# A change to a kernel

A Trainium2 kernel in raw Bass. Each change is traced through the code before it is run; then its result is given, and at the end why.

## The inputs

From the reference program:

~~~python
D_MODEL = 1024
BATCH = 1
SEQ = 512
DEPTH = 2
DEC_BATCH = 8
DEC_SEQ = 1
PAST_LEN = 4096
PAGE_SIZE = 128
GDN_HEADS = D_MODEL // 128
GDN_DK = 128
GDN_DV = 128
GDN_DIM = GDN_HEADS * GDN_DK
CONV_W = 4
GDN_CHUNK = 64
GDN_IN = 4 * GDN_DIM + 2 * GDN_HEADS
MLA_HEADS = D_MODEL // 128
Q_LORA = D_MODEL // 2
KV_LORA = D_MODEL // 4
NOPE_DIM = 128
ROPE_DIM = 64
QK_DIM = NOPE_DIM + ROPE_DIM
V_DIM = 128
MLA_IN = Q_LORA + KV_LORA + ROPE_DIM
ROPE_THETA = 10000.0
ATTN_BLOCK = 128
SOFTMAX_SCALE = QK_DIM ** -0.5
PEER_HEADS = 8
N_KEYS = 128
N_EXPERTS = N_KEYS * N_KEYS
PEER_TOPK = 16
PEER_QDIM = 256
PEER_HALF = PEER_QDIM // 2
PEER_BLOCK = 128
EPS = 1e-6
N_GDN = (DEPTH + 1) // 2
N_MLA = DEPTH // 2
kernel_name = 'hybrid_gdn_mla_peer_step'
~~~

The reference program's inputs, by name, type and shape:

~~~text
x_prompt: float32 [1, 512, 1024]
x_sample: float32 [8, 1, 1024]
cache_latent: float32 [1, 320, 128, 256]
cache_krope: float32 [1, 320, 128, 64]
cache_kscale: float32 [1, 320, 128, 8]
page_table: int32 [8, 32]
state_ssm: float32 [1, 8, 8, 128, 128]
state_conv: float32 [1, 8, 3, 3072]
norm_mix: float32 [2, 1024]
norm_ffn: float32 [2, 1024]
gdn_w_in: float32 [1, 1024, 4112]
gdn_conv_w: float32 [1, 4, 3072]
gdn_a_log: float32 [1, 8]
gdn_dt_bias: float32 [1, 8]
gdn_out_norm: float32 [1, 128]
gdn_w_out: float32 [1, 1024, 1024]
mla_w_in: float32 [1, 1024, 832]
mla_cq_norm: float32 [1, 512]
mla_ckv_norm: float32 [1, 256]
mla_w_uq: float32 [1, 512, 1536]
mla_q_norm: float32 [1, 192]
mla_k_norm: float32 [1, 192]
mla_w_uk: float32 [1, 256, 8, 128]
mla_w_uv: float32 [1, 256, 8, 128]
mla_w_out: float32 [1, 1024, 1024]
peer_w_q: float32 [2, 1024, 2048]
peer_sub_keys: float32 [2, 8, 2, 128, 128]
peer_u: float32 [2, 16384, 1024]
peer_v: float32 [2, 16384, 1024]
~~~

## The kernel

This version passes the check below. Parts that the changes do not touch are left out, as marked.

~~~python
from contextlib import ExitStack
import concourse.bass as bass
from concourse import mybir
ALU = mybir.AluOpType
ACT = mybir.ActivationFunctionType
AX = mybir.AxisListType
F32 = mybir.dt.float32
U32 = mybir.dt.uint32
ds = bass.ds
P = 128
D = 1024
KD = D // P
SEQ = 512
NT = SEQ // P
NS = 8
ROWS = SEQ + NS
H = 8
HD = 128
# ... lines 19 to 21 left out
QL, KL, RD = 512, 256, 64
QK = HD + RD
MIN = QL + KL + RD
PAST = 4096
PAGE = 128
PER = PAST // P
# ... lines 28 to 30 left out
EPS = 1e-6
# ... lines 32 to 34 left out
C_ID, C_ONE, C_UP, C_STRICT, C_NEG, C_LEVEL = 0, 1, 2, 3, 4, 5
LEVELS = 7
N_CONST = C_LEVEL + LEVELS
def after(eng, *waits):
    for sem, value in waits:
        if not isinstance(value, int) or value > 0:
            eng.wait_ge(sem, value)
# ... lines 42 to 48 left out
class Core:
    def __init__(self, nc, ctx, ins, outs):
        self.nc, self.ctx, self.i, self.o = nc, ctx, ins, outs
# ... lines 52 to 56 left out
        self.const = self.sbuf(ctx, "const", [P, N_CONST, P])
# ... lines 58 to 60 left out
    def sbuf(self, ctx, name, shape, dtype=F32):
        self.n += 1
        return ctx.enter_context(self.nc.sbuf_tensor(f"{name}_{self.n}", shape, dtype))
    def psum(self, ctx, name, shape):
        self.n += 1
        return ctx.enter_context(self.nc.psum_tensor(f"{name}_{self.n}", shape, F32))
class Marks:
    def __init__(self, core, prefix, **per):
        self.core, self.per = core, per
        self.sems = {n: core.nc.alloc_semaphore(f"{prefix}_{n}_{core.phase}") for n in per}
        core.phase += 1
    def __getitem__(self, name):
        return self.sems[name]
    def at(self, name, i, k):
        return self.sems[name], i * self.per[name] + k
    def __enter__(self):
        return self
    def __exit__(self, *error):
        if error[0] is None:
            self.core.nc.clear_and_free_semaphores(list(self.sems.values()))
            self.core.nc.all_engine_barrier()
def rows_of(core, t):
    return (core.x[:, t, :], P) if t < NT else (core.xs[:, :], NS)
def norm(core, gain, xn, xns, xnT):
    nc = core.nc
    T = NT + 1
    with Marks(core, "norm", gain=16, sum=T, root=T, inv=2 * T, row=T, turned=2 * T, copied=T, copied2=T) as s, ExitStack() as ctx:
        g = core.sbuf(ctx, "gain", [P, D])
        junk = core.sbuf(ctx, "junk", [P, D])
        stat = core.sbuf(ctx, "stat", [P, 3, NT + 1])
        bank = [core.psum(ctx, "turn", [P, 4, P]) for _ in range(4)]
        def normed(t):
# ... lines 93 to 119 left out
                        dve.tensor_scalar(stat[:n, 1, t:t + 1], stat[:n, 0, t:t + 1], 1.0 / D, EPS, ALU.mult, ALU.add).then_inc(s["inv"], 1)
# ... lines 121 to 125 left out
                        dve.scalar_tensor_tensor(normed(t), x, stat[:n, 2, t:t + 1], g[:n, :], ALU.mult, ALU.mult).then_inc(s["row"], 1)
# ... lines 127 to 148 left out
def gdn_in(core, xnT, oT, F, Fs, taps, cols, srep, gout):
# ... lines 150 to 155 left out
    B = 3
# ... lines 157 to 160 left out
    with Marks(core, "gdn", **{f"landed{w}": 16 for w in range(W)}, first=16, small=32, made=1, raw=1, sraw=1, kept=1, conved=1, silu=1,
# ... lines 162 to 164 left out
        small, made, raw, sraw, kept, conved, silu, sconv, stored, bas, bac, zero = (
# ... lines 166 to 175 left out
        inv = core.sbuf(ctx, "inv", [P, B, SEQ])
# ... lines 177 to 187 left out
        psum = few[:, P:].rearrange("p (k n) -> p k n", k=3)
        sums = [core.psum(ctx, "sums", [P, SEQ]) for _ in range(B)]
        with nc.Block() as block:
# ... lines 191 to 211 left out
            def _(pe):
# ... lines 213 to 227 left out
                for n in range(LOOPED, NC):
# ... lines 229 to 233 left out
                    if n == 27:
                        pe.wait_ge(s["step"], 8)
                        rows = g[:, 0:NT, :].rearrange("p t h -> p (t h)")
# ... lines 237 to 259 left out
                    dve.scalar_tensor_tensor(chan(j), chan(j), HD ** -0.5 if j < H else 1.0, inv[:, j % B, :], ALU.mult, ALU.mult).then_inc(s["normed"], 1)
# ... lines 261 to 379 left out
def gdn_seq(core, oT, F, Fs, cols, srep, gout, os):
# ... lines 381 to 396 left out
    with Marks(core, "seq", rowed=4, summed=2, diff=4, decay=4, masks=4, made=2, signed=2,
# ... lines 398 to 408 left out
        T, U, Y = two("T"), two("U"), two("Y")
# ... lines 410 to 418 left out
        at = s.at
# ... lines 420 to 424 left out
        def packed(bank, t=None):
# ... lines 426 to 432 left out
        with nc.Block() as block:
# ... lines 434 to 492 left out
            def _(pe):
# ... lines 494 to 501 left out
                def turn(out, src):
                    for t in range(NT):
                        last = pe.transpose(out[:, t, :], src[:, t, :], core.ident)
                    return last
# ... lines 506 to 750 left out
        last = dve.tensor_tensor(k.hit[:, p, :, :], wide(k.tabf[:, p, :]),
                                 counting[:n, :].rearrange("p (o b) -> p o b", o=1).to_broadcast([n, TOPK, TOPK]), ALU.is_equal)
        (then if p else step)(last)
    for p in range(2):
        last = dve.tensor_tensor(k.hit[:, p, :, :], k.hit[:, p, :, :], k.sif[:, p:p + 1, :].to_broadcast([n, TOPK, TOPK]), ALU.mult)
# ... lines 756 to 759 left out
def peer(core, layer, oT, os, w_out):
# ... lines 761 to 763 left out
    T = NT + 1
    weight, keys, uv = (core.i[f"{n}{layer}"] for n in ("w_peer", "keys", "uv"))
    with Marks(core, "peer", o_w0=16, o_w1=16, gain=16, o_made=2, o_added=2, square=1, mean=1, root=1, inverse=1, row=1, turned=2, copied=1, copied2=1,
# ... lines 767 to 770 left out
        at = s.at
# ... lines 772 to 776 left out
        xn = core.sbuf(ctx, "xn", [P, NT, D])
        xns = core.sbuf(ctx, "xns", [NS, D])
        xnT = core.sbuf(ctx, "xnT", [P, KD, ROWS])
        stat = core.sbuf(ctx, "stat", [P, 3, T])
# ... lines 781 to 789 left out
        junk, gain = (core.sbuf(ctx, name, [P, D])[:, :] for name in ("junk", "gain"))
# ... lines 791 to 806 left out
        def normed(t):
# ... lines 808 to 815 left out
        with nc.Block() as block:
# ... lines 817 to 852 left out
            def _(act):
# ... lines 854 to 862 left out
                for t in range(T):
# ... lines 864 to 874 left out
                    if t == 1:
                        for p in range(2):
                            after(act, (s["q_first"], 2))
                            act.activation(q[:, p, 0:P], pT[:, p, :], ACT.Copy).then_inc(s["first_out"], 1)
                for p in range(2):
                    queries(0, p, P)
                def head(h, first, last):
                    for t in range(NT):
                        u, a = NT * h + t, t % 2
                        for c in range(TOPK):
# ... lines 885 to 887 left out
                            act.activation(hgg[a][:, c:c + 1], hg[a][:, c:c + 1], ACT.Copy, scale=gate[a][:, c:c + 1]).then_inc(s["factor"], 1)
# ... lines 889 to 891 left out
                            act.activation(diag[:, c % RING, :], core.ident, ACT.Copy, scale=hgg[a][:, c:c + 1]).then_inc(s["diag"], 1)
                            if c == WEIGH_C and not (last and t == NT - 1):
                                weigh(u + 1)
                            if c == WEIGH_C and t == 2:
                                after(act, at("stop", h, TOP_LOW), at("sgate", h, 0))
                                act.activation(ks.e[:, :], ks.tv[:, :], ACT.Exp, bias=ks.low[:, 0:1], accum_out=ks.z[:, 0:1]).then_inc(s["sexped"], 1)
# ... lines 898 to 905 left out
            def _(dve):
                def weighed(v, b):
                    after(dve, at("exped", v, 1))
                    dve.reciprocal(k.z[:, 1:2], k.z[:, 0:1]).then_inc(s["gate"], 1)
# ... lines 910 to 915 left out
                def sums(t):
                    x, n = rows_of(core, t)
                    for e in range(2):
                        xe = x[:, HALF * e:HALF * e + HALF]
                        dve.wait_ge(s["o_made"], 2 * t + e + 1)
                        dve.tensor_tensor(xe, po[t % 2][:n, HALF * e:HALF * e + HALF], xe, ALU.add).then_inc(s["o_added"], 1)
                def norm_of(t):
                    x, n = rows_of(core, t)
                    dve.wait_ge(s["square"], t + 1)
                    dve.tensor_scalar(stat[:n, 1, t:t + 1], stat[:n, 0, t:t + 1], 1.0 / D, EPS, ALU.mult, ALU.add).then_inc(s["mean"], 1)
                    dve.wait_ge(s["root"], t + 1)
                    dve.reciprocal(stat[:n, 2, t:t + 1], stat[:n, 1, t:t + 1]).then_inc(s["inverse"], 1)
                    dve.wait_ge(s["inverse"], t + 1)
                    dve.scalar_tensor_tensor(normed(t), x, stat[:n, 2, t:t + 1], gain[:n, :], ALU.mult, ALU.mult).then_inc(s["row"], 1)
                def second(t):
                    n = rows_of(core, t)[1]
                    dve.wait_ge(s["turned"], 2 * t + 2)
                    dve.tensor_copy(xnT[:, 4:8, P * t:P * t + n], turned_bank(1)[:, :, :n]).then_inc(s["copied2"], 1)
                dve.wait_ge(s["gain"], 16)
# ... lines 935 to 946 left out
                def add(u, t):
                    after(dve, at("pv", u, TOPK))
                    dve.tensor_tensor(core.x[:, t, :], po[t % 2][:, :], core.x[:, t, :], ALU.add).then_inc(s["added"], 1)
                def head(h, first, last):
                    for t in range(NT):
                        u, a = NT * h + t, t % 2
                        more = not (last and t == NT - 1)
                        for c in range(TOPK):
                            after(dve, at(f"landed{c % RING}", u, 16 * (c // RING + 1)))
                            dve.scalar_tensor_tensor(ring[:, c % RING, 0:D], ring[:, c % RING, 0:D], 1.0, xn[:, t, :],
                                                     ALU.mult, ALU.mult, accum_out=hs[a][:, c:c + 1]).then_inc(s["dot"], 1)
# ... lines 958 to 976 left out
                            if c == 13 and t == 2:
                                after(dve, at("sexped", h, 1))
                                dve.reciprocal(ks.z[:, 1:2], ks.z[:, 0:1]).then_inc(s["sgate"], 1)
# ... lines 980 to 982 left out
                for b in range(NS):
                    dve.wait_ge(s["rowed"], b + 1)
                    dve.wait_ge(s[f"landed{b}"], 32 * UNITS + 16)
                    dve.scalar_tensor_tensor(ring[:, b, 0:D], ring[:, b, 0:D], 1.0, row_of(b), ALU.mult, ALU.mult,
                                             accum_out=shs[:, 0, b:b + 1]).then_inc(s["sdot"], 1)
# ... lines 988 to 994 left out
                dve.tensor_tensor(sac[:, :, 0:NS], same[:, :, :], shs[:, 2, :].rearrange("p (b o) -> p b o", o=1).to_broadcast([P, NS, NS]), ALU.mult).then_inc(s["sact"], 1)
# ... lines 996 to 999 left out
                dve.tensor_tensor(core.xs[:, :], svals[:, :], core.xs[:, :], ALU.add).then_inc(s["sadded"], 1)
            @block.tensor
            def _(pe):
                def queries(h, p, k0, k1, start=0):
# ... lines 1004 to 1008 left out
                    if k1 == KD:
                        last.then_inc(s["q_made"], 1)
# ... lines 1011 to 1020 left out
                def project(t):
# ... lines 1022 to 1024 left out
                    for e in range(2):
                        if t == 0:
                            pe.wait_ge(s[f"o_w{e}"], 32)
                        for k in range(KD):
                            rows = oT[:, k, P * t:P * t + P] if t < NT else os[:, k * NS:k * NS + NS]
                            last = pe.matmul(po[t % 2][:n, HALF * e:HALF * e + HALF], rows, wo[:, k, HALF * e:HALF * e + HALF], start=k == 0, stop=k == KD - 1)
                        last.then_inc(s["o_made"], 1)
                def turn(t):
                    n = rows_of(core, t)[1]
                    pe.wait_ge(s["row"], t + 1)
                    if t:
                        pe.wait_ge(s["copied"], t)
                        pe.wait_ge(s["copied2"], t)
                    for k in range(KD):
                        last = pe.transpose(turned_bank(k // 4)[:, k % 4, :n], normed(t)[:, P * k:P * k + P], core.const[:n, C_ID, :n])
                        if k % 4 == 3:
                            last.then_inc(s["turned"], 1)
# ... lines 1042 to 1056 left out
                pe.wait_ge(s["copied"], T)
                pe.wait_ge(s["copied2"], T)
                for p in range(2):
                    queries(0, p, 0, KD, P)
                def head(h, first, last_head):
                    for t in range(NT):
# ... lines 1063 to 1069 left out
                        if last_head and t == NT - 1:
                            pe.wait_ge(s["sgate"], 2 * H)
                            pe.transpose(pT[:, 0, 0:NS], sidx[:, :], core.const[:NS, C_ID, 0:NS])
                            pe.transpose(pT[:, 1, 0:NS], sgate[:, :], core.const[:NS, C_ID, 0:NS]).then_inc(s["flip"], 1)
                        for c in range(TOPK):
# ... lines 1075 to 1079 left out
                            if last_head and t == NT - 1 and c == 12:
                                pe.wait_ge(s["added"], UNITS - 1)
                                pe.wait_ge(s["q_out"], 4 * H)
# ... lines 1083 to 1089 left out
                            if t == 1 and c % 4 == 3 and not last_head:
                                queries(h + 1, 0, c // 2 - 1, c // 2 + 1)
                            if t == 2 and 3 <= c < 11 and not last_head:
                                queries(h + 1, 1, c - 3, c - 2)
                turns(pe, head)
                for b in range(2, NS):
                    pe.wait_ge(s["sdot"], b - 1)
                    sample_row(b)
                pe.wait_ge(s["sact"], 2)
                pe.wait_ge(s["added"], UNITS)
                for b in range(NS):
                    for j in range(4):
                        last = pe.matmul(po[1][32 * j:32 * j + 32, 0:QUARTER], sac[:, b, :], ring[:, b, D + QUARTER * j:D + QUARTER * j + QUARTER], start=b == 0, stop=b == NS - 1)
                last.then_inc(s["spv"], 1)
SCALE = QK ** -0.5
def turned_by(x, cos, sin, t1, t2, rope):
    def half(a, j):
        return a[:, :, j:j + 1, :]
    return [lambda dve: dve.tensor_tensor(t1, x, cos, ALU.mult),
# ... lines 1109 to 1122 stand in the diff
        st = core.sbuf(ctx, "st", [P, T, 3, 2])
        cq = core.sbuf(ctx, "cq", [P, 2, QL])
        t1 = core.sbuf(ctx, "t1", [P, T, RD])
        t2 = core.sbuf(ctx, "t2", [P, T, RD])
        pq = [core.psum(ctx, "pq", [P, QL]) for _ in range(2)]
# ... lines 1128 to 1136 stand in the diff
                sp.dma_start(gq[:, :], core.i["g_cq"].to_broadcast([P, QL])).then_inc(s["gain"], 16)
# ... lines 1138 to 1155 stand in the diff
                            pe.matmul(pq[t % 2][:n, :], xnT[:, k, P * t:P * t + n], w[:, k, 0:QL], start=k == 0, stop=k == KD - 1)
                        after(pe, (s["w_k"], 16))
# ... lines 1158 to 1163 stand in the diff
                        after(pe, at("normed", u, 2), at("rope", u, 4), at("copied", u, 0))
                        eye = core.const[:n, C_ID, :n]
                        for j in range(4):
                            pe.transpose(pt[:, j, :n], cq[:n, u % 2, P * j:P * j + P], eye)
                        for j in range(2):
                            last = pe.transpose(pu[:, j, :n], lat[:n, u, P * j:P * j + P], eye)
                        if u == NT:
                            last = pe.transpose(pu[:RD, 2, :n], kr[:n, u, :], eye)
# ... lines 1172 to 1177 stand in the diff
                        after(act, at("proj", t, 1))
                        if t:
                            after(act, at("square", t, 0))
                        act.activation(junk[:n, 0:QL], pq[t % 2][:n, :], ACT.Square, accum_out=st[:n, t, 0, 0:1]).then_inc(s["square"], 1)
                        act.activation(junk[:n, QL:], pk[t % 2][:n, 0:KL], ACT.Square, accum_out=st[:n, t, 0, 1:2]).then_inc(s["square"], 1)
                        after(act, at("mean", t, 1))
                        act.activation(st[:n, t, 1, :], st[:n, t, 1, :], ACT.Sqrt).then_inc(s["root"], 1)
                    if t:
                        u = t - 1
                        n = P if u < NT else NS
                        after(act, at("turned", u, 1))
                        act.activation(cqT[:, :, P * u:P * u + n], pt[:, :, :n], ACT.Copy).then_inc(s["copied"], 1)
                        act.activation(ckvT[:, :, P * u:P * u + n], pu[:, 0:2, :n], ACT.Copy).then_inc(s["copied"], 1)
                        act.activation(krTs[:, :], pu[:RD, 2, 0:NS] if u == NT else core.const[:RD, C_ID, 0:NS], ACT.Copy).then_inc(s["copied"], 1)
                        if u < NT:
# ... lines 1193 to 1198 stand in the diff
                    after(dve, at("square", t, 2))
                    dve.tensor_scalar(st[:n, t, 1, 0:1], st[:n, t, 0, 0:1], 1.0 / QL, EPS, ALU.mult, ALU.add)
                    dve.tensor_scalar(st[:n, t, 1, 1:2], st[:n, t, 0, 1:2], 1.0 / KL, EPS, ALU.mult, ALU.add).then_inc(s["mean"], 1)
                    after(dve, at("root", t, 1))
                    dve.reciprocal(st[:n, t, 2, :], st[:n, t, 1, :]).then_inc(s["inv"], 1)
                    after(dve, at("inv", t, 1), at("turned", t - 1, 0))
                    dve.scalar_tensor_tensor(cq[:n, t % 2, :], pq[t % 2][:n, :], st[:n, t, 2, 0:1], gq[:n, :], ALU.mult, ALU.mult).then_inc(s["normed"], 1)
                    dve.scalar_tensor_tensor(lat[:n, t, :], pk[t % 2][:n, 0:KL], st[:n, t, 2, 1:2], gk[:n, :], ALU.mult, ALU.mult).then_inc(s["normed"], 1)
                    def four(a):
                        return a.rearrange("p (o j c) -> p o j c", o=1, j=2)
                    ops = turned_by(four(pk[t % 2][:n, KL:]), four(cos[:n, t, :]), four(sin[:n, t, :]), four(t1[:n, t, :]), four(t2[:n, t, :]), four(kr[:n, t, :]))
                    for j, op in enumerate(ops):
# ... lines 1211 to 1226 stand in the diff
        t2 = core.sbuf(ctx, "t2", [P, H, RD])
        krs = core.sbuf(ctx, "krs", [P, T])
        junk = core.sbuf(ctx, "junk", [P, RD])
        st = core.sbuf(ctx, "st", [P, 6, H])
        pq = core.psum(ctx, "pq", [P, QW])
        pk = core.psum(ctx, "pk", [P, H, HD])
        pv = core.psum(ctx, "pv", [P, H, HD])
# ... lines 1234 to 1248 stand in the diff
                    n = P if t < NT else NS
                    def project(out, k_count, xT, w, width):
                        for c in range(0, width, SEQ):
                            for k in range(k_count):
# ... lines 1253 to 1263 stand in the diff
                for t in range(T):
                    n = P if t < NT else NS
                    if t < NT:
                        after(act, at("v_made", t, 1))
                        act.activation(v[:n, t, :, :], pv[:n, :, :], ACT.Copy).then_inc(s["v_out"], 1)
                    after(act, at("k_made", t, 1), at("stat", t, 0), at("k_square", t, 0))
                    act.activation(sqk[:n, :, :], pk[:n, :, :], ACT.Square).then_inc(s["k_square"], 1)
                    act.activation(junk[:n, :], kr[:n, t, :], ACT.Square, accum_out=krs[:n, t:t + 1]).then_inc(s["k_square"], 1)
                    after(act, at("stat", t, 3))
                    act.activation(st[:n, 0, :], st[:n, 1, :], ACT.Sqrt).then_inc(s["root"], 1)
                    after(act, at("q_made", t, 1))
                    act.activation(q[:n, t, :, :], pq[:n, :].rearrange("p (h d) -> p h d", h=H), ACT.Copy).then_inc(s["q_out"], 1)
                    after(act, at("rope", t, 4))
                    act.activation(sq[:n, :, :], q[:n, t, :, :], ACT.Square).then_inc(s["q_square"], 1)
                    after(act, at("stat", t, 10))
# ... lines 1279 to 1285 stand in the diff
                    def wide(a, width):
                        return a.rearrange("p (h o) -> p h o", o=1).to_broadcast([n, H, width])
                    after(dve, at("k_square", t, 2))
                    dve.tensor_reduce(st[:n, 0, :], sqk[:n, :, :], AX.X, ALU.add).then_inc(s["stat"], 1)
                    after(dve, at("stat", t, 1))
                    dve.tensor_scalar(st[:n, 1, :], st[:n, 0, :], krs[:n, t:t + 1], 1.0 / QK, ALU.add, ALU.mult).then_inc(s["stat"], 1)
                    after(dve, at("stat", t, 2))
                    dve.tensor_scalar(st[:n, 1, :], st[:n, 1, :], EPS, None, ALU.add).then_inc(s["stat"], 1)
                    after(dve, at("root", t, 1))
                    dve.reciprocal(ksc[:n, t, :], st[:n, 0, :]).then_inc(s["stat"], 1)
                    after(dve, at("stat", t, 4))
                    dve.tensor_tensor(st[:n, 2, :], ksc[:n, t, :], ksc[:n, t, :], ALU.mult).then_inc(s["stat"], 1)
                    after(dve, at("stat", t, 5))
                    dve.tensor_tensor(st[:n, 2, :], st[:n, 2, :], st[:n, 1, :], ALU.mult).then_inc(s["stat"], 1)
                    after(dve, at("stat", t, 6))
                    dve.tensor_scalar(st[:n, 2, :], st[:n, 2, :], -0.5, 1.5, ALU.mult, ALU.add).then_inc(s["stat"], 1)
                    after(dve, at("stat", t, 7))
                    dve.tensor_tensor(ksc[:n, t, :], ksc[:n, t, :], st[:n, 2, :], ALU.mult).then_inc(s["stat"], 1)
                    after(dve, at("stat", t, 8))
                    dve.tensor_scalar(st[:n, 2, :], ksc[:n, t, :], SCALE, None, ALU.mult).then_inc(s["k_out"], 1)
                    after(dve, at("k_out", t, 1))
                    if t < NT:
                        dve.tensor_tensor(kn[:n, t, :, :], pk[:n, :, :], wide(st[:n, 2, :], HD), ALU.mult).then_inc(s["k_out"], 1)
                        dve.tensor_tensor(kr8[:n, t, :, :], kr[:n, t:t + 1, :].to_broadcast([n, H, RD]), wide(st[:n, 2, :], RD), ALU.mult).then_inc(s["k_out"], 1)
# ... lines 1310 to 1313 left out
                    c4, s4 = (a[:n, t:t + 1, :].rearrange("p o (j c) -> p o j c", j=2).to_broadcast([n, H, 2, RD // 2]) for a in (cos, sin))
                    for j, op in enumerate(turned_by(rot, c4, s4, four(t1[:n, :, :]), four(t2[:n, :, :]), rot)):
                        if j == 3:
                            after(dve, at("rope", t, 3))
                        op(dve).then_inc(s["rope"], 1)
                    after(dve, at("q_square", t, 1))
                    dve.tensor_reduce(st[:n, 3, :], sq[:n, :, :], AX.X, ALU.add).then_inc(s["stat"], 1)
                    after(dve, at("stat", t, 9))
                    dve.tensor_scalar(st[:n, 4, :], st[:n, 3, :], 1.0 / QK, EPS, ALU.mult, ALU.add).then_inc(s["stat"], 1)
                    after(dve, at("root", t, 2))
                    dve.reciprocal(st[:n, 5, :], st[:n, 4, :]).then_inc(s["stat"], 1)
                    after(dve, at("stat", t, 11))
                    dve.tensor_tensor(q[:n, t, :, :], q[:n, t, :, :], wide(st[:n, 5, :], QK), ALU.mult).then_inc(s["q_done"], 1)
                    after(dve, at("q_done", t, 1), at("gains", 0, 1))
                    dve.tensor_tensor(q[:n, t, :, :], q[:n, t, :, :], g[:n, 2:3, :].to_broadcast([n, H, QK]), ALU.mult).then_inc(s["q_done"], 1)
class Pages:
    def __init__(self, core, ctx):
        self.wukT = core.sbuf(ctx, "wukT", [P, H, KL])
        self.ptab = core.sbuf(ctx, "ptab", [P, NS], mybir.dt.int32)
# ... lines 1333 to 1339 stand in the diff
        at = s.at
        def two(name, shape):
            return [core.sbuf(ctx, name, list(shape)) for _ in range(2)]
        qn, qr, knh, krh, vh = (two(n, (P, NT, w)) for n, w in (("qn", P), ("qr", RD), ("knh", P), ("krh", RD), ("vh", P)))
        qnT, knT = two("qnT", (P, SEQ)), two("knT", (P, SEQ))
        qrT, krT = two("qrT", (RD, SEQ)), two("krT", (RD, SEQ))
        p = two("p", (P, NT, SEQ))
        pT = two("pT", (P, NT, SEQ))
        st = two("st", (P, 3, NT))
        bank = [[core.psum(ctx, "bank", [P, SEQ]) for _ in range(4)] for _ in range(2)]
        def head(tile, h, lo, hi):
            return tile[:, 0:NT, ds(h, 1), lo:hi].rearrange("p t o d -> p t (o d)")
        with nc.Block() as block:
            @block.sync
            def _(sp):
                with nc.allow_non_contiguous_dma(reason="a page number for each partition"):
                    for r in range(GRP):
                        sp.dma_start(pages.ptab[r:P:GRP, :], core.i["page_table"].rearrange("b g -> g b")).then_inc(s["page"], 16)
# ... lines 1358 to 1363 stand in the diff
                    for a in range(2):
                        after(pool, at("summed", i, 0))
                        for dst, src, w in ((knh, kn, HD), (krh, kr8, RD), (vh, v, HD)):
                            pool.tensor_copy(dst[a][:, :, :], head(src, 2 * i + a, 0, w)).then_inc(s["k_staged"], 1)
            @block.scalar
            def _(act):
                with act.Fori(0, H // 2) as i:
                    for a in range(2):
                        apart(act, at("q_turned", i, 0))
                        act.activation(qn[a][:, :, :], head(q, 2 * i + a, 0, HD), ACT.Copy).then_inc(s["q_staged"], 1)
                        act.activation(qr[a][:, :, :], head(q, 2 * i + a, HD, QK), ACT.Copy).then_inc(s["q_staged"], 1)
                    for a in range(2):
                        after(act, at("q_turned", i, a + 1))
                        act.activation(qnT[a][:, :], bank[a][0][:, :], ACT.Copy).then_inc(s["q_copied"], 1)
                        act.activation(qrT[a][:, :], bank[a][1][:RD, :], ACT.Copy).then_inc(s["q_copied"], 1)
                    for t in range(NT):
                        for a in range(2):
                            n = P * (t + 1)
                            after(act, at("low", i, 2 * t + a + 1))
                            act.activation(p[a][:, t, 0:n], bank[a][t][:, 0:n], ACT.Exp, bias=st[a][:, 0, t:t + 1],
                                           accum_out=st[a][:, 1, t:t + 1]).then_inc(s["exped"], 1)
                    for t in range(0, NT, 2):
                        for a in range(2):
                            after(act, at("p_turned", i, 2 * t + a + 1))
                            act.activation(pT[a][:, t, 0:P * (t + 1)], bank[a][t][:, 0:P * (t + 1)], ACT.Copy).then_inc(s["p_even"], 1)
                    for a in range(2):
                        apart(act, at("summed", i, a + 1))
                        act.activation(part(oT, 2 * i + a, SEQ), bank[a][0][:, :], ACT.Copy).then_inc(s["out"], 1)
            @block.vector
            def _(dve):
                with dve.Fori(0, H // 2) as i:
                    for a in range(2):
                        after(dve, at("k_turned", i, a + 1))
                        dve.tensor_copy(knT[a][:, :], bank[a][2][:, :]).then_inc(s["k_copied"], 1)
                        dve.tensor_copy(krT[a][:, :], bank[a][3][:RD, :]).then_inc(s["k_copied"], 1)
                    for t in range(NT):
                        for a in range(2):
                            after(dve, at("scored", i, 2 * t + a + 1))
                            dve.tensor_reduce(st[a][:, 0, t:t + 1], bank[a][t][:, 0:P * (t + 1)], AX.X, ALU.max, negate=True).then_inc(s["low"], 1)
                    for t in range(NT):
                        for a in range(2):
                            n = P * (t + 1)
                            after(dve, at("exped", i, 2 * t + a + 1))
                            dve.reciprocal(st[a][:, 2, t:t + 1], st[a][:, 1, t:t + 1]).then_inc(s["inv"], 1)
                            after(dve, at("inv", i, 2 * t + a + 1))
                            dve.tensor_scalar(p[a][:, t, 0:n], p[a][:, t, 0:n], st[a][:, 2, t:t + 1], None, ALU.mult).then_inc(s["p_done"], 1)
                    for t in range(1, NT, 2):
                        for a in range(2):
                            after(dve, at("p_turned", i, 2 * t + a + 1))
                            dve.tensor_copy(pT[a][:, t, 0:P * (t + 1)], bank[a][t][:, 0:P * (t + 1)]).then_inc(s["p_odd"], 1)
                dve.wait_ge(s["page"], 80)
                dve.memset(pages.ptf[:, NS:], 0.0)
                dve.tensor_copy(pages.ptf[:, 0:NS], pages.ptab[:, :]).then_inc(s["number"], 1)
                dve.wait_ge(s["number"], 1)
                dve.scalar_tensor_tensor(pages.ptf[:, 0:NS], pages.ptf[:, 0:NS], float(GRP), pages.rest[:, 0:1].to_broadcast([P, NS]), ALU.mult, ALU.add).then_inc(s["number"], 1)
# ... lines 1419 to 1422 left out
            def _(pe):
                def turn(out, src, width):
                    for t in range(NT):
                        last = pe.transpose(out[:width, P * t:P * t + P], src[:, t, 0:width], core.ident)
                    return last
                with pe.Fori(0, H // 2) as i:
                    for a in range(2):
                        after(pe, at("q_staged", i, 2 * a + 2), at("out", i, 0))
                        turn(bank[a][0], qn[a], HD)
                        turn(bank[a][1], qr[a], RD).then_inc(s["q_turned"], 1)
                        after(pe, at("k_staged", i, 3 * a + 3))
                        turn(bank[a][2], knh[a], HD)
                        turn(bank[a][3], krh[a], RD).then_inc(s["k_turned"], 1)
                    for t in range(NT):
                        n = P * (t + 1)
                        for a in range(2):
# ... lines 1439 to 1441 left out
                            rows = slice(P * t, P * t + P)
                            pe.matmul(out[:, 0:n], qnT[a][:, rows], knT[a][:, 0:n], start=True, stop=False)
                            pe.matmul(out[:, 0:n], qrT[a][:, rows], krT[a][:, 0:n], start=False, stop=False)
                            pe.matmul(out[:, rows], core.ident, core.const[:, C_NEG, :], start=False, stop=True).then_inc(s["scored"], 1)
# ... lines 1446 to 1457 left out
def mla_dec(core, q, ckvT, krTs, ksc, wuv, os, pages):
# ... lines 1459 to 1465 left out
    with Marks(core, "pag", step=17, turned=1, lat_made=1, self_made=1,
# ... lines 1467 to 1469 left out
        at = s.at
        wukT, ptf, idx = pages.wukT, pages.ptf, pages.idx
        c = [core.sbuf(ctx, "c", [P, PER, KL]) for _ in range(2)]
        kr = [core.sbuf(ctx, "kr", [P, PER, RD]) for _ in range(2)]
# ... lines 1474 to 1508 left out
        with nc.Block() as block:
# ... lines 1510 to 1534 left out
            def _(act):
# ... lines 1536 to 1539 left out
                def value_out(i, a):
                    after(act, at("pv", i, a + 1), at("v_turned", i, a))
                    act.activation(vs[:, :], pO[:, :], ACT.Copy).then_inc(s["v_out"], 1)
                def turn(i, first):
                    for a in range(2):
                        for g in range(NG):
                            after(act, at("flip", i, NG * a + g + 1))
                            act.activation(cT[g % 2][:, 0, :, :], b0[g % 2][:, :, :], ACT.Copy).then_inc(s["half0"], 1)
                            act.activation(rT[g % 2][:, :, :], b2[:, :, :], ACT.Copy).then_inc(s["keyr"], 1)
                            if a or not first:
                                if g == 3:
                                    soften(*before(i, a))
                                if g == 6:
                                    value_out(*before(i, a))
# ... lines 1554 to 1557 left out
            def _(pe):
# ... lines 1559 to 1564 left out
                last.then_inc(s["turned"], 1)
# ... lines 1566 to 1636 left out
                def turn(i, first):
                    for a in range(2):
                        for g in range(NG):
                            step(i, a, g, first)
                            if a or not first:
                                {2: maximum, 3: spread_maximum, 4: values, 7: sums}.get(g, lambda i, a: None)(*before(i, a))
# ... lines 1643 to 1656 left out
            def _(dve):
# ... lines 1658 to 1670 left out
                dve.wait_ge(s["turned"], 1)
# ... lines 1672 to 1714 left out
                def divided(i, a):
# ... lines 1716 to 1719 left out
                    for e in range(2):
                        dve.scalar_tensor_tensor(part(olat, e * NS + 2 * i + a, H), m[a][:, 3, :], part(ckvT, e * ROWS + T0 + 2 * i + a, 1),
                                                 pM[:, P + (2 + e) * H:P + (3 + e) * H], ALU.mult, ALU.add).then_inc(s["o"], 1)
                    after(dve, at(f"soft{a}", i, 10), at("o", i, 3 * a + 2))
                    both = olat[:, :, ds(2 * i + a, 1), :].rearrange("p e o h -> p e (o h)")
                    dve.tensor_tensor(both, both, m[a][:, 5:6, :].to_broadcast([P, 2, H]), ALU.mult).then_inc(s["o"], 1)
                def turn(i, first):
                    for a in range(2):
                        for g in range(NG):
                            after(dve, at("flip", i, NG * a + g + 1))
                            dve.tensor_copy(cT[g % 2][:, 1, :, :], b1[g % 2][:, :, :]).then_inc(s["half1"], 1)
                            if g or a or not first:
                                line(i, NG * a + g)
                            if a or not first:
                                {1: largest, 2: over_all, 3: lowered, 6: summed, 7: divided}.get(g, lambda i, a: None)(*before(i, a))
                            if g == 4:
                                apart(dve, at("dotted", i, NG * a + 1))
                                stage(2 * i + a + 1, 1 - a)
                                apart(dve, at(f"lc{a}", i, 16), at(f"ld{a}", i, 16), at(f"lr{a}", i, 16), at(f"lk{a}", i, 16))
                                number(2 * i + 2 + a, a)
# ... lines 1740 to 1746 left out
def load(core):
    nc = core.nc
    with Marks(core, "load", all=48, eps=1) as s, nc.Block() as block:
        @block.sync
        def _(sp):
            sp.dma_start(core.const[:, :, :], core.i["const"]).then_inc(s["all"], 16)
# ... lines 1753 to 1756 left out
        def _(dve):
            dve.memset(core.eps, EPS).then_inc(s["eps"], 1)
# ... lines 1759 to 1762 left out
        def _(sp):
            sp.dma_start(core.o["y_prompt"].rearrange("(t p) d -> p t d", p=P), core.x[:, :, :]).then_inc(s["all"], 16)
            sp.dma_start(core.o["y_sample"], core.xs[:, :]).then_inc(s["all"], 16)
            sp.wait_ge(s["all"], 32)
def gdn_layer(core, oT, os):
    with ExitStack() as ctx:
        F = core.sbuf(ctx, "F", [P, (KINDS - 1) * H, SEQ])
        Fs = core.sbuf(ctx, "Fs", [P, KINDS * H, NS])
        gout = core.sbuf(ctx, "gout", [P, 1])
        cols = core.sbuf(ctx, "cols", [P, 8, NT * H])
        srep = core.sbuf(ctx, "srep", [P, 3, H * NS])
        with ExitStack() as early:
            taps = core.sbuf(early, "taps", [P, QKV, CW, NS])
            xnT = core.sbuf(early, "xnT", [P, KD, ROWS])
            with ExitStack() as rows:
                xn = core.sbuf(rows, "xn", [P, NT, D])
                xns = core.sbuf(rows, "xns", [NS, D])
                norm(core, core.i["norm_mix"][0:1, :], xn, xns, xnT)
# ... lines 1781 to 1812 stand in the diff
        core = Core(nc, ctx, ins, outs)
        oT = core.sbuf(ctx, "oT", [P, H, SEQ])
        os = core.sbuf(ctx, "os", [P, H * NS])
        load(core)
        gdn_layer(core, oT, os)
        peer(core, 0, oT, os, core.i["w_gdn_out"])
        mla_layer(core, oT, os)
        peer(core, 1, oT, os, core.i["w_mla_out"])
        store(core)
def host(x):
    import numpy as np
    def c(a):
        return np.ascontiguousarray(a)
    def slices(w):
        k, n = w.shape
        return c(w.reshape(k // P, P, n // P, P).transpose(2, 1, 0, 3))
    j, i = np.arange(P)[:, None], np.arange(P)[None, :]
    tiles = [i == j, j >= 0, i >= j, i > j, np.where(i <= j, 0.0, NEG)]
# ... lines 1831 to 1835 left out
    cos, sin = np.cos(angle), np.sin(angle)
    return {
        "const": c(np.stack([np.broadcast_to(t, (P, P)).astype(np.float32) for t in tiles], 1)),
# ... lines 1839 to 1882 left out
~~~

## The check

Each version is built for the chip and then run in the instruction-level simulator with its race detector on. The run must end, and the outputs must be finite and agree with the reference within bounds. A version can fail by a data race, a semaphore race, a deadlock, NaN or inf, wrong values, a read of memory that it has not written, or a refusal by the build. The simulator fills memory that was never written with NaN and refuses most reads of bytes that still belong to an earlier tile.

## Change 1, to the kernel above

~~~diff
--- before.py
+++ after.py
@@ -1109,14 +1109,15 @@
             lambda dve: dve.tensor_tensor(half(t2, 0), half(x, 1), half(sin, 0), ALU.mult),
             lambda dve: dve.tensor_tensor(half(t2, 1), half(x, 0), half(sin, 1), ALU.mult),
             lambda dve: dve.tensor_tensor(rope, t1, t2, ALU.add)]
-def mla_in(core, xnT, lat, kr, cqT, ckvT, krTs, cos, sin):
+def mla_in(core, come, gain, w, wk, wq, wuv, g, xn, xns, xnT, lat, kr, cqT, ckvT, krTs, cos, sin):
     nc = core.nc
     T = NT + 1
-    HR = RD // 2
-    with Marks(core, "min", w_q=16, w_k=16, gain=64, proj=1, square=2, mean=1, root=1, inv=1, normed=2, rope=4, turned=1, copied=3,
-               stored=32) as s, ExitStack() as ctx:
+    def row(t):
+        return xn[:, t, :] if t < NT else xns
+    with Marks(core, "min", n_gain=16, n_sum=1, n_mean=1, n_root=1, n_inv=1, n_row=1, n_turned=2, n_copied=1, n_copied2=1,
+               w_q=16, w_k=16, gain=64, proj=1, square=2, mean=1, root=1, inv=1, normed=2, rope=4, turned=1, copied=3) as s, ExitStack() as ctx:
         at = s.at
-        w = core.sbuf(ctx, "w", [P, KD, MIN])
+        stat = core.sbuf(ctx, "stat", [P, 3, T])
         gq = core.sbuf(ctx, "gq", [P, QL])
         gk = core.sbuf(ctx, "gk", [P, KL])
         junk = core.sbuf(ctx, "junk", [P, QL + KL])
@@ -1128,9 +1129,11 @@
         pk = [core.psum(ctx, "pk", [P, KL + RD]) for _ in range(2)]
         pt = core.psum(ctx, "pt", [P, 4, P])
         pu = core.psum(ctx, "pu", [P, 3, P])
+        bank = [core.psum(ctx, "turn", [P, 4, P]) for _ in range(2)]
         with nc.Block() as block:
             @block.sync
             def _(sp):
+                sp.dma_start(gain, core.i["norm_mix"][1:2, :].to_broadcast([P, D])).then_inc(s["n_gain"], 16)
                 wd = core.i["w_mla_in"].rearrange("(k p) n -> p k n", p=P)
                 sp.dma_start(w[:, :, 0:QL], wd[:, :, 0:QL]).then_inc(s["w_q"], 16)
                 sp.dma_start(w[:, :, QL:], wd[:, :, QL:]).then_inc(s["w_k"], 16)
@@ -1138,18 +1141,36 @@
                 sp.dma_start(gk[:, :], core.i["g_ckv"].to_broadcast([P, KL])).then_inc(s["gain"], 16)
                 sp.dma_start(cos[:, :, :], core.i["cos"]).then_inc(s["gain"], 16)
                 sp.dma_start(sin[:, :, :], core.i["sin"]).then_inc(s["gain"], 16)
+                sp.dma_start(wk, core.i["w_uk"].rearrange("(k p) n -> p k n", p=P)).then_inc(come["w_k"], 16)
+                sp.dma_start(wuv[:, :, :], core.i["w_uv"].rearrange("(k p) n -> p k n", p=P)).then_inc(come["w_v"], 16)
+                sp.dma_start(wq[:, :, :], core.i["w_uq"].rearrange("(k p) n -> p k n", p=P)).then_inc(come["w_q"], 16)
+                sp.dma_start(g[:, 0, :], core.i["g_q"].to_broadcast([P, QK])).then_inc(come["gain"], 16)
+                sp.dma_start(g[:, 1, :], core.i["g_k"].to_broadcast([P, QK])).then_inc(come["gain"], 16)
                 sp.wait_ge(s["normed"], 2 * T)
                 sp.wait_ge(s["rope"], 4 * T)
                 for name, tile in (("lat", lat), ("kr", kr)):
-                    sp.dma_start(core.o[name + "_p"].rearrange("(t p) r -> p t r", p=P), tile[:, 0:NT, :]).then_inc(s["stored"], 16)
-                    sp.dma_start(core.o[name + "_s"], tile[:NS, NT, :]).then_inc(s["stored"], 16)
-                sp.wait_ge(s["stored"], 64)
+                    sp.dma_start(core.o[name + "_p"].rearrange("(t p) r -> p t r", p=P), tile[:, 0:NT, :]).then_inc(come["stored"], 16)
+                    sp.dma_start(core.o[name + "_s"], tile[:NS, NT, :]).then_inc(come["stored"], 16)
             @block.tensor
             def _(pe):
+                def turn(t):
+                    n = rows_of(core, t)[1]
+                    pe.wait_ge(s["n_row"], t + 1)
+                    if t:
+                        pe.wait_ge(s["n_copied"], t)
+                        pe.wait_ge(s["n_copied2"], t)
+                    for k in range(KD):
+                        last = pe.transpose(bank[k // 4][:, k % 4, :n], row(t)[:, P * k:P * k + P], core.const[:n, C_ID, :n])
+                        if k % 4 == 3:
+                            last.then_inc(s["n_turned"], 1)
+                turn(0)
+                turn(1)
                 pe.wait_ge(s["w_q"], 16)
                 for t in range(T + 1):
                     if t < T:
                         n = P if t < NT else NS
+                        pe.wait_ge(s["n_copied"], t + 1)
+                        pe.wait_ge(s["n_copied2"], t + 1)
                         if t >= 2:
                             after(pe, at("rope", t - 1, 0), at("normed", t - 1, 0))
                         for k in range(KD):
@@ -1158,6 +1179,8 @@
                         for k in range(KD):
                             last = pe.matmul(pk[t % 2][:n, :], xnT[:, k, P * t:P * t + n], w[:, k, QL:], start=k == 0, stop=k == KD - 1)
                         last.then_inc(s["proj"], 1)
+                        if t + 2 < T:
+                            turn(t + 2)
                     if t:
                         u = t - 1
                         n = P if u < NT else NS
@@ -1172,6 +1195,18 @@
                         last.then_inc(s["turned"], 1)
             @block.scalar
             def _(act):
+                for t in range(NT + 3):
+                    if t <= NT:
+                        x, n = rows_of(core, t)
+                        act.activation(row(t), x, ACT.Square, accum_out=stat[:n, 0, t:t + 1]).then_inc(s["n_sum"], 1)
+                    if 1 <= t <= NT + 1:
+                        n = rows_of(core, t - 1)[1]
+                        act.wait_ge(s["n_mean"], t)
+                        act.activation(stat[:n, 1, t - 1:t], stat[:n, 1, t - 1:t], ACT.Sqrt).then_inc(s["n_root"], 1)
+                    if t >= 2:
+                        n = rows_of(core, t - 2)[1]
+                        act.wait_ge(s["n_turned"], 2 * (t - 2) + 1)
+                        act.activation(xnT[:, 0:4, P * (t - 2):P * (t - 2) + n], bank[0][:, :, :n], ACT.Copy).then_inc(s["n_copied"], 1)
                 for t in range(T + 1):
                     if t < T:
                         n = P if t < NT else NS
@@ -1193,6 +1228,21 @@
                             after(act, at("copied", u, 3))
             @block.vector
             def _(dve):
+                for t in range(NT + 2):
+                    if t <= NT:
+                        x, n = rows_of(core, t)
+                        dve.wait_ge(s["n_sum"], t + 1)
+                        dve.tensor_scalar(stat[:n, 1, t:t + 1], stat[:n, 0, t:t + 1], 1.0 / D, EPS, ALU.mult, ALU.add).then_inc(s["n_mean"], 1)
+                        dve.wait_ge(s["n_root"], t + 1)
+                        dve.reciprocal(stat[:n, 2, t:t + 1], stat[:n, 1, t:t + 1]).then_inc(s["n_inv"], 1)
+                        if t == 0:
+                            dve.wait_ge(s["n_gain"], 16)
+                        dve.wait_ge(s["n_inv"], t + 1)
+                        dve.scalar_tensor_tensor(row(t), x, stat[:n, 2, t:t + 1], gain[:n, :], ALU.mult, ALU.mult).then_inc(s["n_row"], 1)
+                    if t:
+                        n = rows_of(core, t - 1)[1]
+                        dve.wait_ge(s["n_turned"], 2 * (t - 1) + 2)
+                        dve.tensor_copy(xnT[:, 4:8, P * (t - 1):P * (t - 1) + n], bank[1][:, :, :n]).then_inc(s["n_copied2"], 1)
                 dve.wait_ge(s["gain"], 64)
                 for t in range(T):
                     n = P if t < NT else NS
@@ -1211,16 +1261,13 @@
                         if j == 3:
                             after(dve, at("rope", t, 3))
                         op(dve).then_inc(s["rope"], 1)
-def mla_qkv(core, lat, kr, cqT, ckvT, cos, sin, q, kn, kr8, v, ksc, wuv):
+def mla_qkv(core, come, wk, wq, g, lat, kr, cqT, ckvT, cos, sin, q, kn, kr8, v, ksc, wuv):
     nc = core.nc
     T = NT + 1
     QW = H * QK
-    with Marks(core, "qkv", w_k=16, w_v=16, w_q=16, gain=32, gains=1, q_made=1, q_out=1, k_made=1, v_made=1, v_out=1, k_square=2, q_square=1, rope=4, stat=11,
-               root=2, k_out=3, q_done=2, stored=32) as s, ExitStack() as ctx:
+    with Marks(core, "qkv", gains=1, q_made=1, q_out=1, k_made=1, v_made=1, v_out=1, k_square=2, q_square=1, rope=4, stat=11,
+               root=2, k_out=3, q_done=2) as s, ExitStack() as ctx:
         at = s.at
-        wq = core.sbuf(ctx, "wq", [P, 4, QW])
-        wk = core.sbuf(ctx, "wk", [P, 2, H * HD])
-        g = core.sbuf(ctx, "g", [P, 3, QK])
         sq = core.sbuf(ctx, "sq", [P, H, QK])
         sqk = core.sbuf(ctx, "sqk", [P, H, HD])
         t1 = core.sbuf(ctx, "t1", [P, H, RD])
@@ -1234,15 +1281,10 @@
         with nc.Block() as block:
             @block.sync
             def _(sp):
-                sp.dma_start(wk[:, :, :], core.i["w_uk"].rearrange("(k p) n -> p k n", p=P)).then_inc(s["w_k"], 16)
-                sp.dma_start(wuv[:, :, :], core.i["w_uv"].rearrange("(k p) n -> p k n", p=P)).then_inc(s["w_v"], 16)
-                sp.dma_start(wq[:, :, :], core.i["w_uq"].rearrange("(k p) n -> p k n", p=P)).then_inc(s["w_q"], 16)
-                sp.dma_start(g[:, 0, :], core.i["g_q"].to_broadcast([P, QK])).then_inc(s["gain"], 16)
-                sp.dma_start(g[:, 1, :], core.i["g_k"].to_broadcast([P, QK])).then_inc(s["gain"], 16)
                 sp.wait_ge(s["stat"], 11 * T)
-                sp.dma_start(core.o["ksc_p"].rearrange("(t p) r -> p t r", p=P), ksc[:, 0:NT, :]).then_inc(s["stored"], 16)
-                sp.dma_start(core.o["ksc_s"], ksc[:NS, NT, :]).then_inc(s["stored"], 16)
-                sp.wait_ge(s["stored"], 32)
+                sp.dma_start(core.o["ksc_p"].rearrange("(t p) r -> p t r", p=P), ksc[:, 0:NT, :]).then_inc(come["k_stored"], 16)
+                sp.dma_start(core.o["ksc_s"], ksc[:NS, NT, :]).then_inc(come["k_stored"], 16)
+                sp.wait_ge(come["stored"], 64)
             @block.tensor
             def _(pe):
                 for t in range(T):
@@ -1253,11 +1295,11 @@
                                 last = pe.matmul(out[:n, c:c + SEQ], xT[:, k, P * t:P * t + n], w[:, k, c:c + SEQ], start=k == 0, stop=k == k_count - 1)
                         return last
                     if t < NT:
-                        after(pe, at("v_out", t, 0), (s["w_v"], 16))
+                        after(pe, at("v_out", t, 0), (come["w_v"], 16))
                         project(pv[:, :, :].rearrange("p h d -> p (h d)"), 2, ckvT, wuv, H * HD).then_inc(s["v_made"], 1)
-                    after(pe, at("k_out", t, 0), (s["w_k"], 16))
+                    after(pe, at("k_out", t, 0), (come["w_k"], 16))
                     project(pk[:, :, :].rearrange("p h d -> p (h d)"), 2, ckvT, wk, H * HD).then_inc(s["k_made"], 1)
-                    after(pe, at("q_out", t, 0), (s["w_q"], 16))
+                    after(pe, at("q_out", t, 0), (come["w_q"], 16))
                     project(pq, 4, cqT, wq, QW).then_inc(s["q_made"], 1)
             @block.scalar
             def _(act):
@@ -1279,7 +1321,7 @@
                     act.activation(st[:n, 4, :], st[:n, 4, :], ACT.Sqrt).then_inc(s["root"], 1)
             @block.vector
             def _(dve):
-                dve.wait_ge(s["gain"], 32)
+                dve.wait_ge(come["gain"], 32)
                 dve.tensor_tensor(g[:, 2, :], g[:, 0, :], g[:, 1, :], ALU.mult).then_inc(s["gains"], 1)
                 for t in range(T):
                     n = P if t < NT else NS
@@ -1333,7 +1375,7 @@
         self.rest = core.sbuf(ctx, "rest", [P, 1])
         self.ptf = core.sbuf(ctx, "ptf", [P, NS + 2])
         self.idx = [core.sbuf(ctx, "idx", [P, 1], U32) for _ in range(2)]
-def mla_seq(core, q, kn, kr8, v, oT, pages):
+def mla_seq(core, come, q, kn, kr8, v, oT, pages):
     nc = core.nc
     with Marks(core, "att", q_staged=4, k_staged=6, q_turned=2, k_turned=2, q_copied=4, k_copied=4, scored=2 * NT, low=2 * NT, exped=2 * NT,
                inv=2 * NT, p_done=2 * NT, p_turned=2 * NT, p_even=NT, p_odd=NT, summed=2, out=2, page=80, wuk=16, number=2) as s, ExitStack() as ctx:
@@ -1358,6 +1400,7 @@
                 sp.dma_start(pages.rest[:, :], core.i["rest"]).then_inc(s["page"], 16)
                 sp.dma_start(pages.wukT[:, :, :], core.i["w_ukT"]).then_inc(s["wuk"], 16)
                 sp.wait_ge(s["wuk"], 16)
+                sp.wait_ge(come["k_stored"], 32)
             @block.gpsimd
             def _(pool):
                 with pool.Fori(0, H // 2) as i:
@@ -1781,32 +1824,34 @@
             gdn_in(core, xnT, oT, F, Fs, taps, cols, srep, gout)
         gdn_seq(core, oT, F, Fs, cols, srep, gout, os)
 def mla_layer(core, oT, os):
-    with ExitStack() as ctx:
+    with Marks(core, "come", w_k=16, w_v=16, w_q=16, gain=32, stored=64, k_stored=32) as come, ExitStack() as ctx:
         ckvT = core.sbuf(ctx, "ckvT", [P, 2, ROWS])
         krTs = core.sbuf(ctx, "krTs", [RD, NS])
         ksc = core.sbuf(ctx, "ksc", [P, NT + 1, H])
         wuv = core.sbuf(ctx, "wuv", [P, 2, H * HD])
         q = core.sbuf(ctx, "q", [P, NT + 1, H, QK])
         pages = Pages(core, ctx)
+        w_in = q[:, :, :, :].rearrange("p t h d -> p (t h d)")[:, 0:KD * MIN].rearrange("p (k n) -> p k n", k=KD)
+        wk = oT[:, 0:2 * H * HD // SEQ, :].rearrange("p h n -> p (h n)").rearrange("p (k n) -> p k n", k=2)
         with ExitStack() as keys:
             kn = core.sbuf(keys, "kn", [P, NT, H, HD])
             kr8 = core.sbuf(keys, "kr8", [P, NT, H, RD])
             v = core.sbuf(keys, "v", [P, NT, H, HD])
+            gain, xns = kn[:, 0, :, :].rearrange("p h d -> p (h d)"), kn[:NS, 1, :, :].rearrange("p h d -> p (h d)")
             with ExitStack() as early:
                 lat = core.sbuf(early, "lat", [P, NT + 1, KL])
                 kr = core.sbuf(early, "kr", [P, NT + 1, RD])
                 cqT = core.sbuf(early, "cqT", [P, QL // P, ROWS])
                 cos = core.sbuf(early, "cos", [P, NT + 1, RD])
                 sin = core.sbuf(early, "sin", [P, NT + 1, RD])
+                wq = core.sbuf(early, "wq", [P, QL // P, H * QK])
+                g = core.sbuf(early, "g", [P, 3, QK])
                 with ExitStack() as normed:
                     xnT = core.sbuf(normed, "xnT", [P, KD, ROWS])
-                    with ExitStack() as rows:
-                        xn = core.sbuf(rows, "xn", [P, NT, D])
-                        xns = core.sbuf(rows, "xns", [NS, D])
-                        norm(core, core.i["norm_mix"][1:2, :], xn, xns, xnT)
-                    mla_in(core, xnT, lat, kr, cqT, ckvT, krTs, cos, sin)
-                mla_qkv(core, lat, kr, cqT, ckvT, cos, sin, q, kn, kr8, v, ksc, wuv)
-            mla_seq(core, q, kn, kr8, v, oT, pages)
+                    xn = v[:, :, :, :].rearrange("p t h d -> p t (h d)")
+                    mla_in(core, come, gain, w_in, wk, wq, wuv, g, xn, xns, xnT, lat, kr, cqT, ckvT, krTs, cos, sin)
+                mla_qkv(core, come, wk, wq, g, lat, kr, cqT, ckvT, cos, sin, q, kn, kr8, v, ksc, wuv)
+            mla_seq(core, come, q, kn, kr8, v, oT, pages)
         mla_dec(core, q, ckvT, krTs, ksc, wuv, os, pages)
 def program(nc, ins, outs):
     with ExitStack() as ctx:
~~~

### Trace

1. Hunks in order.
- `mla_in` signature and Marks: nine `n_*` semaphores are added, `stored` is dropped, tile `w` is replaced by the argument `w`, and `stat` `[P, 3, T]` is added.
- PSUM: `bank`, two `[P, 4, P]` tiles, is added.
- SP: the gain load is added, five prefetches arrive on `come`, and the `lat`/`kr` stores move to `come["stored"]` with no wait in this block.
- PE: `turn(t)` is added, with `turn(0)` and `turn(1)` up front, `n_copied`/`n_copied2` waits per tile, and `turn(t + 2)` after each projection with `t + 2 < T`.
- ACT and DVE: a whole norm loop is put in front of each engine's old loop.
- `mla_qkv`: `wk`, `wq`, `g` become arguments, waits go to `come`, the stores go to `k_stored`, and SP waits `stored` 64.
- `mla_seq`: SP waits `k_stored` 32.
- `mla_layer`: `come` is made; `w_in` is laid in `q`, `wk` in `oT`, `gain`/`xns` in `kn`, `xn` in `v`; `wq` and `g` go into `early`; `norm` is no longer called.

2. Do the aliases fit? `q` has 5·8·192 = 7680 floats per partition and `KD * MIN` = 8·832 = 6656. `oT[:, 0:4, :]` has 2048 floats, which is 2·1024 for `wk`. `v` has 4·1024, which is `xn`. `kn[:, 0]` and `kn[:NS, 1]` have 1024 each. All fit, and all regroup adjacent free dims without moving partitions.

3. Is there room for two more PSUM tiles? pq 2, pk 2, pt 1, pu 1 and turn 2 make eight tiles of at most 2 KiB. With one bank each that is exactly the eight banks, the same total `mla_seq` takes with its 2×4 `bank`. It fits.

4. SBUF in the new `mla_in`, bytes per partition. Core: const 6144, x 16384, xs 4096, which is 26624. oT and os: 16640, giving 43264. Layer: ckvT 4160, krTs 32, ksc 160, wuv 8192, q 30720, giving 86528. Pages: 8276, giving 94804. Keys: 40960, giving 135764. Early: 5120 + 1280 + 8320 + 1280 + 1280 + 24576 + 2304 = 44160, giving 179924. xnT 16640 gives 196564. Local: 60 + 2048 + 1024 + 3072 + 120 + 4096 + 1280 + 1280 = 12980, giving 209544. The Trainium skill's SBUF page gives about 208 KiB = 212992 usable. The old peak in `mla_in`, with the 26624-byte `w` and without wq and g, is 209228 by the same sum. Growth is 316 bytes with 3448 spare before the few unseen Core bytes. It very probably fits.

5. Do the prefetch semaphores have proper waits? PE waits `come["w_v"]`, `come["w_k"]`, `come["w_q"]` at 16 each. DVE waits `come["gain"]` at 32 for two DMAs. SP waits `stored` 64 for four stores before `early` is released, and `k_stored` 32 in `mla_seq`. `come` is cleared only when `mla_layer` leaves, after all of these. No hazard appears here. `wk` in `oT` is consumed by PE in `mla_qkv`, and `mla_seq` writes `oT` only after that phase's `all_engine_barrier`.

6. Norm, first trips. ACT squares tile 0 into `row(0)` and raises `n_sum` to 1. DVE waits that, makes the mean and raises `n_mean`. ACT at t=1 squares tile 1, waits `n_mean` 1 and raises `n_root` to 1. DVE takes the reciprocal, waits `n_inv` 1 and writes `row(0)`, raising `n_row` to 1. The overwrite of ACT's junk in `row(0)` is ordered by `n_sum`. PE `turn(0)` then raises `n_turned` to 2. DVE at t=1 finishes `row(1)` and copies `bank[1]` (needs 2), so `n_copied2` is 1. ACT at t=2 copies `bank[0]` (needs 1), so `n_copied` is 1. PE `turn(1)` needs `n_row` 2 and both copies at 1, and raises `n_turned` to 4. These trips run.

7. PE main loop with T = 5. At t=0: `pe.wait_ge(s["n_copied"], 1)` and its partner are met, tile 0 is projected, `proj` is 1, and `0 + 2 < 5` calls `turn(2)`. That needs `n_row` 3 and copies at 2; ACT at t=3 and DVE at t=2 supply the copies of tile 1. `n_turned` becomes 6. `if t:` is false.

8. At t=1: copies at 2 are met, tile 1 goes into the second pair `pq[1]`/`pk[1]`, and `t >= 2` is false. `turn(3)` needs `n_row` 4 and copies at 3: ACT at t=4 and DVE at t=3 copy tile 2. `n_turned` becomes 8. Then `if t:` gives u=0 and `after(pe, at("normed", u, 2), at("rope", u, 4), at("copied", u, 0))`. The values are `normed` ≥ 2 and `rope` ≥ 4; `copied` at 0 is skipped by `after`.

9. Who raises `normed` and `rope`? Only DVE's old loop, through `.then_inc(s["normed"], 1)` on `cq` and `lat` and `op(dve).then_inc(s["rope"], 1)`. Can DVE reach it? In DVE's queue the norm loop `for t in range(NT + 2)` comes first, followed by `dve.wait_ge(s["gain"], 64)` and `for t in range(T)`.

10. DVE norm trips: t=4 normalises the sample tile (`n_row` 5), then copies tile 3 after `n_turned` 2·3+2 = 8, which `turn(3)` provides. t=5 only copies tile 4: `dve.wait_ge(s["n_turned"], 2 * (t - 1) + 2)` is 10. The two increments from 8 to 10 come from `turn(4)`, called only in PE's iteration t=2 after its projection, since `2 + 2 < 5`.

11. PE has not reached iteration 2: it stands in iteration 1 at `normed` ≥ 2. DVE stands at `n_turned` ≥ 10 with `normed` = 0. Does ACT offer a way out? ACT at t=6 waits `n_turned` 2·4+1 = 9, again tile 4, before its old loop, so `square` and `root` are not raised either. The cycle is PE → DVE's `normed`/`rope` → DVE's `n_turned` 10 → PE's `turn(4)`. Each engine follows its own instruction stream, so no later `turn(4)` passes the wait.

12. Is it dependent on timing? The counts are fixed by program order: with two initial turns plus one per trip, only tiles 0 to 3 are turned before PE's first need of `normed`. Even without the u=0 block, iteration t=2 waits `at("rope", 1, 0)` = 4 before `turn(4)`. Every schedule stops.

13. Weighing. The reused buffers, `come` counts and PSUM all close; SBUF is tight but grew by only 316 bytes. No unordered access was found on the path up to the stall. The fault met first, and certain, is the circular wait in `mla_in`: PE at `normed` ≥ 2, DVE at `n_turned` ≥ 10, ACT at `n_turned` ≥ 9. The forecast is a hang, with a small remainder for a refusal over space.

Verdict before the run: it deadlocks (chance of passing: 2 in 100).

### Result

The version deadlocked.

~~~text
DeadlockException: Deadlock detected!
simulate(): machine quiescent with 12 timeline(s) still parked — deadlock:
  Core 0: DVE waits for PE, PE waits for DVE.
  The program has branches, so an instruction said to be still to come may never run.
  Core 0: DVE is stuck at I-10569 (TensorCopy, kernel.py:1245): min_n_turned_6 (Sem113) is 8 and must be >= 10. PE I-10363 (Matmult, kernel.py:1163) would add 1, but comes 29 instructions after I-10329, where PE is stuck; 1 more instruction would add to it.
  Core 0: PE is stuck at I-10329 (EventSemaphore, just before kernel.py:1190): min_normed_6 (Sem124) is 0 and must be >= 2. DVE I-10577 (TensorScalarPtr, kernel.py:1255) would add 1, but comes 5 instructions after I-10569, where DVE is stuck; 9 more instructions would add to it.
  Core 0: ACT is stuck at I-10473 (Activation, kernel.py:1209): min_n_turned_6 (Sem113) is 8 and must be >= 9. PE I-10363 (Matmult, kernel.py:1163) would add 1, but comes 29 instructions after I-10329, where PE is stuck; 1 more instruction would add to it.
  Core 0: SP is stuck at I-10240 (EventSemaphore, just before kernel.py:1152): min_
~~~

## Trying a fix

Step 11 found this circular wait. In the message, PE misses `normed` 2, which DVE would raise; DVE and ACT miss `n_turned` 10 and 9 with 8 raised. Both missing increments are in `turn(4)`. One more initial turn brings it before that wait and keeps the overlap.

~~~diff
--- before.py
+++ after.py
@@ -1166,4 +1166,5 @@
                 turn(0)
                 turn(1)
+                turn(2)
                 pe.wait_ge(s["w_q"], 16)
                 for t in range(T + 1):
@@ -1180,6 +1181,6 @@
                             last = pe.matmul(pk[t % 2][:n, :], xnT[:, k, P * t:P * t + n], w[:, k, QL:], start=k == 0, stop=k == KD - 1)
                         last.then_inc(s["proj"], 1)
-                        if t + 2 < T:
-                            turn(t + 2)
+                        if t + 3 < T:
+                            turn(t + 3)
                     if t:
                         u = t - 1
~~~

`turn(3)` now follows projection 0 and `turn(4)` projection 1, before the `normed` wait. `turn(4)` needs `n_row` 5 and four copies of each half; DVE and ACT supply these from `n_turned` 8 and 7, which `turn(3)` completes. Then 10 frees both norm loops. Each turn still waits for the copies out of its two banks, and no space is added. The remaining risk is a race in the later phases, which the hang kept from running. Chance of passing: 90 in 100.

The patched version passed the check.

The passing run confirms that `turn(4)` before PE's `normed` wait ends the hang, and it shows no later race; the patched version was not run on a chip. The patch cures the cycle and adds no wait. "Keeps the overlap" is too broad: `turn(2)`, which followed projection 0, now precedes it. "Each turn still waits" is false for `turn(0)`, whose copy waits `if t:` skips.

## Why change 1 failed

The deciding rule is that the waits of several engines must not form a cycle in which each wait stands, in its own engine's stream, ahead of the increment that another wait of the cycle needs. It rests on the code and the message.

Before the change, `norm` was a phase of its own, closed by the `all_engine_barrier` in `Marks`, so all five tiles were turned before `mla_in` began.

The Trainium skill's architecture page gives each engine its own instruction stream synchronized through semaphores, so a chip would hang too (not run).

The trace in hindsight. The forecast was right. Steps 10 and 11 decided it and hold. Step 12 rightly adds that trip 2's `at("rope", t - 1, 0)`, which is 4, would also precede `turn(4)`.

Step 4's sum recounts to 209544 bytes, a growth of 316; it left a few unseen Core bytes open. The built program settles the space doubt and also step 3's eight banks. The passing run of the patched version settles the aliased tiles and the `come` counts for the simulator only. The trace named no second fault.

To carry over. When two per-tile loops are merged on one engine but kept as consecutive loops on others, compare the first point where the merged engine waits on a later loop with the last count that the earlier loops need from it. All of that count must be issued before the wait.
